# A change to a kernel

A Trainium2 kernel in raw Bass. Each change is traced through the code before it is run; then its result is given, and at the end why.

## The inputs

From the reference program:

~~~python
D_MODEL = 1024
BATCH = 1
SEQ = 256
DEPTH = 1
HEAD_DIM = 64
N_NSA_HEADS = 8
N_NSA_KV = 2
NSA_REP = N_NSA_HEADS // N_NSA_KV
N_FOX_HEADS = 4
N_SB_HEADS = 4
D_NSA = N_NSA_HEADS * HEAD_DIM
D_FOX = N_FOX_HEADS * HEAD_DIM
D_SB = N_SB_HEADS * HEAD_DIM
D_MIX = D_NSA + D_FOX + D_SB
N_NSA_BRANCH = 3
CMP_LEN = 32
CMP_STRIDE = 16
CMP_HIDDEN = 128
SEL_LEN = 64
SEL_TOPK = 16
WINDOW = 512
Q_BLOCK = 128
N_EXPERTS = 32
TOP_K = 4
D_EXPERT = D_MODEL
SWIGLU_LIMIT = 7.0
SWIGLU_ALPHA = 1.702
MOE_BLOCK = 256
DEEPNORM_ALPHA = (2 * DEPTH) ** 0.25
DEEPNORM_BETA = (8 * DEPTH) ** -0.25
LN_EPS = 1e-5
RMS_EPS = 1e-6
NEG_INF = -1e30
FORGET_BIAS_INIT = 3.0
COL_NSA_Q = D_NSA
COL_NSA_KV = N_NSA_BRANCH * 2 * N_NSA_KV * HEAD_DIM
COL_NSA_GATE = N_NSA_BRANCH * N_NSA_HEADS
COL_FOX_QKV = 3 * D_FOX
COL_FOX_F = N_FOX_HEADS
COL_SB_QKV = 3 * D_SB
OFF_NSA_KV = COL_NSA_Q
OFF_NSA_GATE = OFF_NSA_KV + COL_NSA_KV
OFF_FOX_QKV = OFF_NSA_GATE + COL_NSA_GATE
F32 = jnp.float32
~~~

The reference program's inputs, by name, type and shape:

~~~text
x: float32 [1, 256, 1024]
w_in: float32 [1, 1024, 2844]
b_in: float32 [1, 2844]
cmp_pos_k: float32 [1, 32, 64]
cmp_pos_v: float32 [1, 32, 64]
cmp_w1_k: float32 [1, 2048, 128]
cmp_w2_k: float32 [1, 128, 64]
cmp_w1_v: float32 [1, 2048, 128]
cmp_w2_v: float32 [1, 128, 64]
g_out: float32 [1, 1024]
w_out: float32 [1, 1024, 1024]
ln1_g: float32 [1, 1024]
ln1_b: float32 [1, 1024]
router_w: float32 [1, 1024, 32]
router_b: float32 [1, 32]
w_gate_up: float32 [1, 32, 1024, 2048]
b_gate_up: float32 [1, 32, 2048]
w_down: float32 [1, 32, 1024, 1024]
b_down: float32 [1, 32, 1024]
ln2_g: float32 [1, 1024]
ln2_b: float32 [1, 1024]
~~~

## The kernel

This version passes the check below. Parts that the changes do not touch are left out, as marked.

~~~python
from contextlib import ExitStack
import concourse.bass as bass
from concourse import mybir
ALU = mybir.AluOpType
ACT = mybir.ActivationFunctionType
AX = mybir.AxisListType
F32 = mybir.dt.float32
BF16 = mybir.dt.bfloat16
U32 = mybir.dt.uint32
I32 = mybir.dt.int32
P = 128
TOKENS = 256
TB = TOKENS // P
D = 1024
KT = D // P
DH = 64
CMP_LEN, CMP_STRIDE, CMP_BLOCKS = 32, 16, 16
N_EXPERTS = 32
TOP_K = 4
PAIRS = N_EXPERTS // 2
IN_ORDER = 3
# ... lines 22 to 24 left out
EXPERTS_PADDED = N_EXPERTS + 2
GU_CHUNKS = 4
DN_CHUNKS = 4
assert KT == 2 * GU_CHUNKS == 2 * DN_CHUNKS
ALPHA = 2.0 ** 0.25
# ... lines 30 to 33 left out
NOT_ROUTED = -4096.0
# ... lines 35 to 42 left out
def hybrid_layer(nc, x, w_in, b_in, pos_k, pos_v, w1_k, w2_k, w1_v, w2_v, g_out, w_out, ln1_g, ln1_b,
                 router_w, router_b, w_gu, b_gu, w_dn, b_dn, ln2_g, ln2_b, out):
    with ExitStack() as ctx:
        def sb(name, cols, dt=F32):
            return ctx.enter_context(nc.sbuf_tensor(name, [P, cols], dt))
# ... lines 48 to 69 left out
            def take(cols, **shape):
                a = region[:, at[0]:at[0] + cols]
                at[0] += cols
                if shape:
                    names = " ".join(shape)
                    a = a.rearrange(f"p ({names}) -> p {names}", **shape)
                return a
            return take
        X = sb("X", TB * D)
        x_sb = X[:, :].rearrange("p (b d) -> p b d", b=TB)
# ... lines 80 to 83 left out
        take = carver(S2[:, :])
        x1T = take(KT * TOKENS, k=KT, t=TOKENS)
# ... lines 86 to 89 left out
        rw = take(KT * N_EXPERTS, k=KT, e=N_EXPERTS)
        take = carver(S2[:, KT * TOKENS:])
# ... lines 92 to 94 left out
        take = carver(S2[:, :])
# ... lines 96 to 99 left out
        actT = take(512, c=4, s=P)
        ysb = take(1024, n=2, d=512)
# ... lines 102 to 109 left out
        CT = take(TB * P, b=TB, t=P)
        oh = take(TB * P, b=TB, s=P)
        sel = take(2 * SLOTS, e=2, s=SLOTS)
# ... lines 113 to 123 stand in the diff
        pidx = take(SLOTS)
        posm = take(EXPERTS_PADDED * TB, e=EXPERTS_PADDED, b=TB)
        wts = take(EXPERTS_PADDED * TB, e=EXPERTS_PADDED, b=TB)
        lg = take(TB * N_EXPERTS, b=TB, e=N_EXPERTS)
        msk = take(TB * N_EXPERTS, b=TB, e=N_EXPERTS)
# ... lines 129 to 131 left out
        rb = take(N_EXPERTS)
# ... lines 133 to 136 left out
        curx = take(2)
        xw = take(2)
        ecnt = take(2)
# ... lines 140 to 145 stand in the diff
        take = carver(reg_b)
        QUARTER = GU // GU_CHUNKS
        qn = take(4 * TOKENS, r=4, t=TOKENS)
# ... lines 149 to 153 left out
        take = carver(reg_b[:, QUARTER:])
# ... lines 155 to 164 left out
        take = carver(reg_b[:, QUARTER:QUARTER + 4096])
# ... lines 166 to 168 left out
        take = carver(reg_b[:, QUARTER + 4096:QUARTER + 4096 + 4 * 288])
# ... lines 170 to 172 left out
        take = carver(reg_b[:, kv2_at:QUARTER])
# ... lines 174 to 177 left out
        take = carver(S2[:, 5888:])
# ... lines 179 to 187 left out
        take = carver(reg_a[:, 0:GU // 2])
# ... lines 189 to 192 left out
        sp = [take(768) for _ in range(2)]
# ... lines 194 to 199 left out
        lgT = S2[:, 6400:6656].rearrange("p (b t) -> p b t", b=TB)
        take = take_b
# ... lines 202 to 217 left out
        PB = [ctx.enter_context(nc.psum_tensor(f"PB{i}", [P, 512], F32)) for i in range(8)]
# ... lines 219 to 227 left out
        s_gul = [[sem(f"s_gul{e}{c}") for c in range(GU_CHUNKS)] for e in range(2)]
        s_dnl = [[sem(f"s_dnl{e}{c}") for c in range(DN_CHUNKS)] for e in range(2)]
# ... lines 230 to 254 left out
        NU = len(units)
        NSA = 8
        op_order = [(0, b, h) for b in range(TB) for h in range(2)] + \
# ... lines 258 to 263 stand in the diff
        def need(eng, what):
            n, v = ready[what]
            eng.wait_ge(s[n], v)
        def chain(eng, name):
            n = [0]
            def link(ins):
                n[0] += 1
                ins.then_inc(s[name], 1)
                eng.wait_ge(s[name], n[0])
            return link
        @block.sync
        def _(sp_):
            sp = sp_
            sp.dma_start(x_sb, x[0].rearrange("(b p) d -> p b d", p=P)).then_inc(s["x_in"], 16)
# ... lines 278 to 288 left out
            def load_gu(i, par, c):
                kk = KT // GU_CHUNKS
                src = gu_v[2 * i + par] if isinstance(i, int) else gu_v[bass.ds(2 * i + par, 1)].rearrange("e p h m n -> (e p) h m n")
                sp.dma_start(gu_slot[par][:, kk * c:kk * c + kk, :], src[:, c // 2, 2 * (c % 2):2 * (c % 2) + 2, :]).then_inc(s_gul[par][c], 16)
# ... lines 293 to 296 left out
            def count_extra_blocks(e):
                n = sp.value_load(nx[0:1, e:e + 1] if isinstance(e, int) else nx[0:1, bass.ds(e, 1)], min_val=0, max_val=MAX_EXTRA)
                sp.reg_add(xcount, xcount, n)
# ... lines 300 to 313 left out
            for t, src in ((lng, ln1_g), (lnb, ln1_b)):
                sp.dma_start(t, src[0:1, :].broadcast_to([P, D])).then_inc(s["ln_ld"], 16)
# ... lines 316 to 332 left out
            sp.wait_ge(s["nx_ok"], 1)
            def next_gu(i, par):
                for c in range(GU_CHUNKS):
                    xc = use_by_extra_blocks(c)
                    sp.wait_ge(s["guc"], i * (2 * GU_CHUNKS) + (par * GU_CHUNKS + c + 1))
                    sp.wait_ge(s["xguc"], xc)
                    load_gu(i + 1, par, c)
            def next_dn(i, par):
                for c in range(DN_CHUNKS):
                    xc = use_by_extra_blocks(c)
                    sp.wait_ge(s["dn_used"], i * (2 * DN_CHUNKS) + (par * DN_CHUNKS + c + 1))
                    sp.wait_ge(s["xdnc"], xc)
                    load_dn(i + par, 1 - par, c)
            with sp.Fori(0, PAIRS - 1 - IN_ORDER) as i:
                for par in range(2):
# ... lines 348 to 358 stand in the diff
            sp.wait_ge(s["xguc"], use_by_extra_blocks(GU_CHUNKS - 1))
            for t, src in ((fg, ln2_g), (fb, ln2_b)):
                sp.dma_start(t, src[0:1, :].broadcast_to([P, D])).then_inc(s["ln2_ld"], 16)
# ... lines 362 to 367 left out
        @block.gpsimd
        def _(pool):
            link = chain(pool, "p_self")
# ... lines 371 to 376 stand in the diff
                        pattern=[[-1, P]], channel_multiplier=1))
            sel_op(out=causal[:, P:384], in_=causal[:, P:384], compare_op=ALU.is_ge, fill=MASKED, base=P,
                   pattern=[[-1, 256]], channel_multiplier=1).then_inc(s["tables"], 1)
            pool.iota(dist[:, 0:P], [[1, P]], base=0, channel_multiplier=-1,
                      allow_small_or_imprecise_dtypes=True).then_inc(s["tables"], 1)
            pool.iota(dist[:, P:384], [[1, 256]], base=-P, channel_multiplier=-1,
# ... lines 383 to 386 left out
            sel_op(out=le_ones[:, 0:P], in_=le_ones[:, 0:P], compare_op=ALU.is_ge, fill=0.0, base=0,
                   pattern=[[1, P]], channel_multiplier=-1).then_inc(s["tables"], 1)
            link(pool.memset(neg_ge, -1.0))
            sel_op(out=neg_ge, in_=neg_ge, compare_op=ALU.is_ge, fill=0.0, base=0,
                   pattern=[[-1, P]], channel_multiplier=1).then_inc(s["tables"], 1)
# ... lines 392 to 394 left out
            pool.tensor_scalar(pidx[32:64, :], pidx[32:64, :], -32.0, None, ALU.add).then_inc(s["tables"], 1)
            pool.wait_ge(s["tables"], 7)
            link(pool.memset(avail, 1.0))
            sel_op(out=avail[:, 0:1], in_=avail[:, 0:1], compare_op=ALU.is_ge, fill=0.0, base=-(CMP_LEN - 1),
                   pattern=[[0, 1]], channel_multiplier=1).then_inc(s["tables"], 1)
# ... lines 400 to 402 left out
            sel_op(out=before[:, 0:P], in_=before[:, 0:P], compare_op=ALU.is_ge, fill=0.0, base=-1,
                   pattern=[[1, P]], channel_multiplier=-1).then_inc(s["tables"], 1)
# ... lines 405 to 407 left out
            link(sel_op(out=vmask, in_=vmask, compare_op=ALU.is_ge, fill=0.0, base=0, pattern=[[-16, 8]],
                        channel_multiplier=1))
            sel_op(out=vmask, in_=vmask, compare_op=ALU.is_ge, fill=0.0, base=15, pattern=[[16, 8]],
                   channel_multiplier=-1).then_inc(s["masks"], 1)
            pool.memset(kcz, 0.0).then_inc(s["masks"], 1)
            link(pool.memset(cm, 0.0))
            sel_op(out=cm, in_=cm, compare_op=ALU.is_ge, fill=MASKED, base=-(CMP_LEN - 1),
                   pattern=[[P, TB], [-CMP_STRIDE, 16]], channel_multiplier=1).then_inc(s["masks"], 1)
            pool.wait_ge(s["proj"], NL)
            for t, base, fill in ((strict_add, 0.0, MASKED), (strict_01, 1.0, 0.0)):
                link(pool.memset(t, base))
                link(sel_op(out=first_keys(t), in_=first_keys(t), compare_op=ALU.is_ge, fill=fill, base=-1,
                            pattern=[[0, 2], [1, 256]], channel_multiplier=-1))
                sel_op(out=last_keys(t), in_=last_keys(t), compare_op=ALU.is_ge, fill=fill, base=-1,
                       pattern=[[0, 2], [1, P]], channel_multiplier=-1).then_inc(s["masks"], 1)
            for j in range(2):
# ... lines 424 to 426 left out
                pool.tensor_tensor(zm[j], zc[j], strict_add, ALU.add).then_inc(s["zmk"], 1)
# ... lines 428 to 440 left out
        def _(act):
# ... lines 442 to 482 left out
            act.activation(gs, gs, ACT.Exp, scale=-1.0).then_inc(s["g_exp"], 1)
# ... lines 484 to 486 left out
            act.activation(PcT, PB[4][:, 0:256], ACT.Copy).then_inc(s["csc"], 1)
# ... lines 488 to 496 left out
            def pta(u):
# ... lines 498 to 500 left out
                act.activation(PT[u % 2][:, 0:384], PB[4][:, 0:384], ACT.Copy).then_inc(s["pta"], 1)
            def squares(i):
                kind, r = o_order[i]
                last = {"nsa": 2 * r + 2, "fox": 9 + r, "sb": NU + 1 + r}[kind]
                act.wait_ge(s["pv"], last)
                ps = PB[6 + i % 2][:, 0:256]
                g = {"nsa": 0, "fox": 1, "sb": 2}[kind]
                first = r == 0
# ... lines 509 to 511 left out
                act.activation(oT[:, i, :], ps, ACT.Copy, scale=cols[:, G_OUT_COL + i:G_OUT_COL + i + 1]).then_inc(s["oscaled"], 1)
            for t in range(NSA + 3):
                if t < NSA:
                    exps(t)
                if t == 1:
                    act.wait_ge(s["pct"], 1)
                    act.activation(PcT, PB[5][:, 0:256], ACT.Copy).then_inc(s["pct_sb"], 1)
# ... lines 519 to 531 left out
            act.activation(y[:, 1, :], x_sb[:, 1, :], ACT.Copy, scale=ALPHA).then_inc(s["xa"], 1)
# ... lines 533 to 552 left out
            act.dma_start(bgu[32:32 + N_EXPERTS, 0:D], b_gu[0][:, D:2 * D]).then_inc(s["bgu_ld"], 16)
            for b in range(TB):
                for h in range(2):
                    act.wait_ge(s["x1t"], 2 * b + h + 1)
                    act.activation(x1T[:, 4 * h:4 * h + 4, P * b:P * b + P],
# ... lines 558 to 564 stand in the diff
                act.dma_start(ysb[32 * r:32 * r + 32, h, :], b_dn[0][:, 512 * h:512 * h + 512]).then_inc(s["bdn_ld"], 16)
            for b in range(TB):
                act.wait_ge(s["ract"], b + 1)
                act.activation(lg[:, b, :], lg[:, b, :], ACT.Exp).then_inc(s["rsum"], 1)
            def slots_to_sbuf(h, bank, n):
                act.wait_ge(s["ga"], n)
                act.activation(xg[:, 4 * h:4 * h + 4, :].rearrange("p k s -> p (k s)"), PB[bank][:, :], ACT.Copy)\
# ... lines 572 to 576 left out
            def extra_slots():
# ... lines 578 to 580 left out
                act.activation(xrows, PB[4][:, 0:256], ACT.Copy).then_inc(s["xgs"], 1)
                act.wait_ge(s["xgt"], xc)
                act.activation(yx[:, 0:KT * XSLOTS], PB[4][:, 256:512], ACT.Copy).then_inc(s["xxg"], 1)
# ... lines 584 to 594 left out
            def extra_outputs():
                act.wait_ge(s["xdnc"], act.snap(act.snap(xcount, min_val=0, max_val=96) * 4 + DN_CHUNKS, min_val=1, max_val=4 * 97))
                act.activation(yx, PB[6][:, :], ACT.Copy).then_inc(s["xyd"], 1)
# ... lines 598 to 600 left out
            def act_columns(bank, n):
                act.wait_ge(s["at"], n)
                act.activation(actT[:, :, :].rearrange("p c s -> p (c s)"), PB[bank][:, :], ACT.Copy)\
                   .then_inc(s["actT"], 1)
            def combine_weights(n):
                act.wait_ge(s["ct"], n)
                act.wait_ge(s["comb"], n)
                act.activation(CT[:, :, :].rearrange("p b t -> p (b t)"), PB[6][:, 0:256], ACT.Copy)\
                   .then_inc(s["ct_sb"], 1)
            def expert_output(e, n):
                act.wait_ge(s["dn_used"], n * DN_CHUNKS)
                act.activation(ysb[64 * e:64 * e + 64, 1, :], PB[7][64:128, :], ACT.Copy).then_inc(s["ysb_ok"], 1)
            def extra_blocks(t):
                n = act.value_load(nx[0:1, t:t + 1] if isinstance(t, int) else nx[0:1, bass.ds(t, 1)], min_val=0,
                                   max_val=MAX_EXTRA)
                with act.If(n > 0):
                    with act.Fori(0, n):
                        extra_slots()
                        extra_sigmoid()
                        extra_act_copy()
# ... lines 621 to 634 stand in the diff
                act_columns(5, 2 * i + 2)
                slots_to_sbuf(1, 4, 2 * i + 4)
                expert_output(1, 2 * i + 2)
                sigmoid(2 * i + 3)
# ... lines 639 to 658 stand in the diff
            def every_fourth(a, m):
                return a.rearrange("p (q m) -> p m q", m=4)[:, m, :]
            def mm(o, l, r, start, stop):
                return mm_(o, l, r, start=start, stop=stop, skip_group_check=True)
            pe.wait_ge(s["cst"], 1)
            for n in (4, 4, 1):
                mm(PB[7][:, 0:P * n], ident, ident.unsqueeze(1).broadcast_to([P, n, P]), True, True)
            pe.wait_ge(s["x_in"], 16)
            for b4 in range(4):
                for k in (2 * b4, 2 * b4 + 1):
                    for b in range(TB):
                        ins = tr(PB[b4][:, (k % 2) * 256 + P * b:(k % 2) * 256 + P * b + P],
                                 x_sb[:, b, P * k:P * k + P], ident)
                ins.then_inc(s["xt_ps"], 1)
            pe.wait_ge(s["rows_ld"], 16 * 8)
            tr(PB[7][:, 0:N_ROWS], rows[0:N_ROWS, :], ident[0:N_ROWS, 0:N_ROWS]).then_inc(s["rows_ps"], 1)
            pe.wait_ge(s["xt_sb"], 4)
# ... lines 676 to 681 stand in the diff
                grp = fdict[base][2] if base in fdict else toks[base][3]
                pe.wait_ge(s_win[grp], 16)
                if n >= NL:
# ... lines 685 to 688 left out
                for k in range(KT):
                    if base in fdict:
                        c = fdict[base][1]
# ... lines 692 to 747 left out
            def transposes(u):
                pe.wait_ge(s["scaled"], u + 1)
                l = L[u % 3]
                for h in range(2):
# ... lines 752 to 759 left out
                    tr(PB[4 + h][:, 256:384], l[:, 384 + 256 * h:512 + 256 * h], ident).then_inc(s["pts"], 1)
            def values(u):
# ... lines 762 to 768 left out
                for h in range(2):
# ... lines 770 to 772 left out
                    first = kind == "fox" or (kind == "sel" and r % 2 == 0)
# ... lines 774 to 846 left out
            def out_project(n):
# ... lines 848 to 850 left out
                if n >= 6:
                    pe.wait_ge(s["ymix"], n - 4)
# ... lines 853 to 882 left out
            pe.wait_ge(s["ymix"], 1)
# ... lines 884 to 892 left out
            out_project(5)
            group_squares(2)
            for n in range(6, 12):
# ... lines 896 to 904 stand in the diff
                        pe.wait_ge(s["ymix"], 12)
                    for k in range(4):
                        ins = tr(PB[x1t_bank(b, h)][:, P * k:P * k + P],
                                 x_sb[:, b, P * (4 * h + k):P * (4 * h + k) + P], ident)
                        if k < 2:
                            ins.then_inc(s[("xguc", "xdnc")[k]], 1)
                    ins.then_inc(s["x1t"], 1)
                if b == 0:
                    pe.wait_ge(s["ymix"], 11)
                stay_busy(PB[3], 1)
                for k in range(KT):
# ... lines 916 to 935 stand in the diff
                        ins = mm(PB[bank][:, P * k:P * k + P], x_sb[:, b, P * (4 * h + k):P * (4 * h + k) + P],
                                 oh[:, b, :], k == 0 and b == 0, b == TB - 1)
                if k == 3:
                    ins.then_inc(s["ga"], 1)
            def combine(parts=range(4)):
                for n in parts:
                    b, h = n // 2, n % 2
                    ins = mm(acc(b, h)[:, :], CT[:, b, :], ysb[:, h, :], False, False)
                if n == 3:
                    ins.then_inc(s["comb"], 1)
            def gate_up_chunk(c, e):
                for k in range(2 * c, 2 * c + 2):
                    for n in range(4):
                        ins = mm(PB[4 + n // 2][64 * (n % 2):64 * (n % 2) + 64, :], xg[:, k, 64 * e:64 * e + 64],
                                 gu_slot[e][:, k, 512 * n:512 * n + 512], k == 0, False)
                return ins
# ... lines 952 to 957 left out
            def gate_up_bias(e):
                for n in range(4):
                    r = 32 * (n // 2)
                    ins = mm(PB[4 + n // 2][64 * (n % 2):64 * (n % 2) + 64, :], sel[r:r + 32, e, :],
                             bgu[r:r + 32, 512 * (n % 2):512 * (n % 2) + 512], False, True)
                return ins
# ... lines 964 to 968 left out
            def gate_up(e, loaded, n):
                for c in range(GU_CHUNKS):
                    pe.wait_ge(s_gul[e][c], 16 * loaded)
                    gate_up_chunk(c, e).then_inc(s["guc"], 1)
                pe.wait_ge(s["oht"], n)
                gate_up_bias(e).then_inc(s["gu"], 1)
            def down_chunk(c):
                for k in range(2 * c, 2 * c + 2):
                    for h in range(2):
                        ins = mm(PB[7][64 * h:64 * h + 64, :], actT[:, k % 4, 64 * (k // 4):64 * (k // 4) + 64],
                                 dn_slot[:, k, 512 * h:512 * h + 512], k == 0, k == KT - 1)
                return ins
            def extra_down_chunk(c):
                for k in range(2 * c, 2 * c + 2):
                    for h in range(2):
                        r = 64 * h + 32 * (k % 2)
# ... lines 985 to 998 stand in the diff
                    ins = tr(PB[5][:, P * c:P * c + P], every_fourth(act_sb, c), ident)
                ins.then_inc(s["at"], 1)
            def weight_transposes():
                for b in range(TB):
                    ins = tr(PB[6][:, P * b:P * b + P], ohw[:, b, :], ident)
                ins.then_inc(s["ct"], 1)
            pe.wait_ge(s["ohs"], 1)
            gather(0, 6)
            gather(1, 7)
# ... lines 1008 to 1020 stand in the diff
            def extra_gather():
                pe.reg_add(xcount, xcount, 1)
                xc = pe.snap(xcount, min_val=1, max_val=96)
                pe.wait_ge(s["xoh"], xc)
                for b in range(TB):
                    for q in range(4):
                        ins = mm(PB[4][32 * q:32 * q + 32, 0:256], ohx[:, b, :], x_sb[:, b, 256 * q:256 * q + 256],
# ... lines 1028 to 1043 left out
            def extra_combine():
                xc = pe.snap(xcount, min_val=1, max_val=96)
                pe.wait_ge(s["xyd"], xc)
                for b in range(TB):
                    for h in range(2):
                        mm(acc(b, h)[:, :], CTx[64 * h:64 * h + 64, b, :], yx[64 * h:64 * h + 64, :], False, False)
            def extra_blocks(e, loaded, t, activated, slots_copied, outputs_copied):
                count = pe.value_load(nx[0:1, t:t + 1] if isinstance(t, int) else nx[0:1, bass.ds(t, 1)], min_val=0,
                                      max_val=MAX_EXTRA)
                with pe.If(count > 0):
                    with pe.Fori(0, count):
                        pe.wait_ge(s["act"], activated)
                        pe.wait_ge(s["xg_ok"], slots_copied)
                        extra_gather()
                        for c in range(GU_CHUNKS):
# ... lines 1059 to 1066 stand in the diff
                        pe.wait_ge(s["xactT"], xc)
                        for c in range(DN_CHUNKS):
                            pe.wait_ge(s_dnl[e][c], 16 * loaded)
# ... lines 1070 to 1087 stand in the diff
                gather(0, 6)
                extra_blocks(1, i + 1, 2 * i + 1, 2 * i + 2, 2 * i + 3, 2 * i + 1)
                act_transposes(2 * i + 2)
                gather(1, 4)
                down(1, i + 1, 2 * i + 2)
# ... lines 1093 to 1139 stand in the diff
            link = chain(dve, "v_self")
            ts, tt, stt, cp = dve.tensor_scalar, dve.tensor_tensor, dve.scalar_tensor_tensor, dve.tensor_copy
            dve.wait_ge(s["tables"], 3)
            dve.wait_ge(s["cst"], 1)
            link(tt(fold2, ident[:, 0:64], ident[:, 64:128], ALU.add))
            tt(fold, fold2[:, 0:32], fold2[:, 32:64], ALU.add).then_inc(s["foldok"], 1)
            for r in range(4):
                for g in range(2):
                    stt(alibi[:, 2 * r + g, :], dist, slope(4 * g + r), causal, ALU.mult, ALU.add)
            for b in (0, 2):
                dve.wait_ge(s["xt_ps"], b + 1)
                cp(xT[:, 2 * b:2 * b + 2, :].rearrange("p k t -> p (k t)"), PB[b][:, :]).then_inc(s["xt_sb"], 1)
            dve.wait_ge(s["rows_ps"], 1)
            cp(cols, PB[7][:, 0:N_ROWS]).then_inc(s["kvp_ok"], 1)
# ... lines 1154 to 1156 left out
            def evict(n):
# ... lines 1158 to 1162 left out
                base = name.split(".")[0]
# ... lines 1164 to 1186 left out
            ts(gs, V[:, :, V_GATE:V_GATE + 24], -80.0, None, ALU.max).then_inc(s["g_in"], 1)
            dve.wait_ge(s["hid"], 1)
            cp(hx, PB[4][:, 0:P]).then_inc(s["hid"], 1)
# ... lines 1190 to 1202 left out
            tt(hu, h2, ha, ALU.mult).then_inc(s["hid_dve"], 1)
# ... lines 1204 to 1214 left out
            tt(VCZ, PB[7][:, 0:DH].unsqueeze(1).broadcast_to([P, 8, DH]),
               vmask.unsqueeze(2).broadcast_to([P, 8, DH]), ALU.mult).then_inc(s["kcv_sb"], 1)
# ... lines 1217 to 1221 left out
            tt(Lc3, Lc3, cmx.unsqueeze(2).broadcast_to([P, 16, 16]), ALU.subtract).then_inc(s["cexp_in"], 1)
            evict(11)
            def compressed_probabilities():
# ... lines 1225 to 1232 left out
                tt(Lc3, Lc3, csm.unsqueeze(2).broadcast_to([P, 16, 16]), ALU.mult).then_inc(s["pc"], 1)
            def ttr(u):
# ... lines 1235 to 1247 left out
                ts(nmx[u % 3], m, -1.0, None, ALU.mult).then_inc(s["ttr"], 1)
            def scale(u):
# ... lines 1250 to 1273 left out
            for t in range(NSA + 3):
# ... lines 1275 to 1286 left out
                if t == 7:
                    dve.wait_ge(s["lf_act"], 1)
                    stt(lf, V[:, :, V_F:V_F + 4], 0.0, lt, ALU.min, ALU.subtract).then_inc(s["logf"], 1)
                    dve.wait_ge(s["logf"], 1)
                    for b in range(TB):
                        cp(lfb[:, b, :, :], lf[:, b, :].unsqueeze(2).broadcast_to([P, 4, P])).then_inc(s["logf"], 1)
                if t == NSA + 1:
                    dve.wait_ge(s["clq"], 1)
                    cp(ncq.rearrange("p b h -> p (b h)"), PB[3][:, 0:8]).then_inc(s["clq_sb"], 1)
# ... lines 1296 to 1304 left out
            def copy_sb_scores(j):
                dve.wait_ge(s["zs"], j + 1)
                cp(zc[j][:, 0:384], PB[0][:, 0:384])
                cp(zc[j][:, 384:768], PB[1][:, 0:384]).then_inc(s["zcp"], 1)
            def softplus(j):
# ... lines 1310 to 1312 left out
                tt(sp[j], sp[j], strict_01, ALU.mult).then_inc(s["spm"], 1)
# ... lines 1314 to 1333 left out
            def mean_square(g):
                dve.wait_ge(s["ssqm"], 2 * g + 2)
                ts(rms[:, 2 * g:2 * g + 2], PB[0][:, 2 * g:2 * g + 2], 1.0 / (512, 256, 256)[g], RMS_EPS, ALU.mult,
                   ALU.add).then_inc(s["rms_in"], 1)
            def add_mixed(n):
# ... lines 1339 to 1341 left out
                if n > 0:
                    dve.wait_ge(s["ymix"], n)
                yh = y[:, b, 512 * h:512 * h + 512]
                stt(yh, PB[op_bank[n]][:, :], rms[:, 2 * g + b:2 * g + b + 1], yh, ALU.mult, ALU.add)\
                    .then_inc(s["ymix"], 1)
            mean_square(0)
            dve.wait_ge(s["xa"], 1)
# ... lines 1349 to 1364 left out
            def norm(v, b, n, g, bt, dst, loaded, place=lambda a: a, view=lambda a: a):
                o = 24 + 4 * b
                link(dve.bn_aggr(st[:, o:o + 2], st[:, 12 * b:12 * b + 12]))
                ts(st[:, o + 1:o + 2], st[:, o + 1:o + 2], LN_EPS, None, ALU.add).then_inc(s["lnstat"], 1)
                dve.wait_ge(s[loaded], 48 if loaded == "ln_ld" else 32)
# ... lines 1370 to 1374 left out
                for h in range(2):
                    c = slice(512 * h, 512 * h + 512)
                    yield stt(place(dst[:, b, c]), view(v[:, b, c]), st[:, o + 2:o + 3], view(bt[:, c]), ALU.mult, ALU.add)
            for b in range(TB):
                for n in ((6,), (8, 9, 10))[b]:
                    add_mixed(n)
                dve.wait_ge(s["ymix"], (7, 11)[b])
                link(half_stats(y, b, 0))
                add_mixed((7, 11)[b])
                dve.wait_ge(s["ymix"], (8, 12)[b])
                link(half_stats(y, b, 1))
                for ins in norm(y, b, b + 1, lng, lnb, x_sb, "ln_ld", by_rows, in_order):
# ... lines 1387 to 1393 stand in the diff
                link(tt(oh4[:, b, :, :], iota_s[:, 0:N_EXPERTS].unsqueeze(2).broadcast_to([P, N_EXPERTS, 4]),
                        idx4f[:, 4 * b:4 * b + 4].unsqueeze(1).broadcast_to([P, N_EXPERTS, 4]), ALU.is_equal))
                dve.tensor_reduce(msk[:, b, :], oh4[:, b, :, :], AX.X, ALU.add).then_inc(s["route"], 1)
                ts(lg[:, b, :], lg[:, b, :], m8[:, b, 0:1], None, ALU.subtract).then_inc(s["ract"], 1)
            dve.wait_ge(s["x1ok"], 2 * TB)
# ... lines 1399 to 1417 stand in the diff
                dst = nx[:, 0:N_EXPERTS] if j == MAX_EXTRA - 1 else n_sum[j % 2]
                ins = stt(dst, count, float(SLOTS + XSLOTS * j), n_sum[(j - 1) % 2], ALU.is_gt, ALU.add)
                if j < MAX_EXTRA - 1:
                    link(ins)
            ins.then_inc(s["nx_ok"], 1)
            for b in range(TB):
                dve.wait_ge(s["rsum"], b + 1)
                link(dve.tensor_tensor_reduce(lg[:, b, :], lg[:, b, :], msk[:, b, :], 1.0, 0.0, ALU.mult, ALU.add,
# ... lines 1426 to 1433 left out
            def one_hots(step):
# ... lines 1435 to 1440 left out
                ins.then_inc(s["ohs"], 1)
            def expert_rows(e):
                ts(sel[:, e, :], pidx, ecnt[:, e:e + 1], None, ALU.is_equal).then_inc(s["oht"], 1)
            def next_expert_rows(e, n):
                ts(ecnt[:, e:e + 1], ecnt[:, e:e + 1], 2.0, None, ALU.add).then_inc(s["cse"], 1)
# ... lines 1446 to 1454 left out
            def activations(gate, up, rows, a, g_ok, clip, sig, done, count):
                g, u, a = gt[0:rows, :], ut[0:rows, :], a[0:rows, :]
                ts(g, gate, LIMIT, None, ALU.min).then_inc(s[g_ok], 1)
                ts(u, up, LIMIT, -LIMIT, ALU.min, ALU.max).then_inc(s[clip], 1)
                dve.wait_ge(s[clip], count)
                dve.wait_ge(s[sig], count)
                stt(a, u, 1.0, a, ALU.add, ALU.mult).then_inc(s[done], 1)
# ... lines 1462 to 1465 left out
            def extra_one_hots():
# ... lines 1467 to 1471 left out
                ts(curx, curx, -float(XSLOTS), None, ALU.add).then_inc(s["xcur"], 1)
# ... lines 1473 to 1485 left out
            def expert_activations(n):
                dve.wait_ge(s["gu"], n)
                activations(PB[4][:, :], PB[5][:, :], P, act_sb, "g_ok", "clip", "sig", "act", n)
            def expert_output(e, n):
                dve.wait_ge(s["dn_used"], n * DN_CHUNKS)
                cp(ysb[64 * e:64 * e + 64, 0, :], PB[7][0:64, :]).then_inc(s["ysb_dv"], 1)
# ... lines 1492 to 1494 left out
            def first_extra_slots(t):
                at = (lambda a: a[:, t:t + 1, :]) if isinstance(t, int) else (lambda a: a[:, bass.ds(t, 1), :])
                n = extra_count(t)
                with dve.If(n > 0):
                    ts(curx, at(posm).rearrange("p e b -> p (e b)"), -float(SLOTS - XSLOTS), None, ALU.add)
                    cp(xw, at(wts).rearrange("p e b -> p (e b)")).then_inc(s["xin"], 1)
# ... lines 1501 to 1503 left out
            def extra_blocks(t, activations_done):
                n = extra_count(t)
                with dve.If(n > 0):
                    extra_activations(activations_done)
                dve.nop()
                with dve.If(n > 1):
                    with dve.Fori(1, n):
                        extra_one_hots()
                        extra_activations(activations_done)
                dve.nop()
            def next_one_hots(i):
                cp(curp, posm[:, 2:4, :].rearrange("p e b -> p (e b)") if isinstance(i, int) else
                   posm[:, bass.ds(2 * i + 2, 2), :].rearrange("p e b -> p (e b)"))
                cp(curw, wts[:, 2:4, :].rearrange("p e b -> p (e b)") if isinstance(i, int) else
                   wts[:, bass.ds(2 * i + 2, 2), :].rearrange("p e b -> p (e b)")).then_inc(s["cur"], 1)
                dve.wait_ge(s["cur"], i + 1)
                dve.wait_ge(s["ct"], i + 1)
                dve.wait_ge(s["ga"], 2 * i + 2)
                one_hots(1)
            first_extra_slots(0)
# ... lines 1524 to 1531 stand in the diff
                extra_blocks(2 * i + 1, 2 * i + 2)
                expert_output(1, 2 * i + 2)
                first_extra_slots(2 * i + 2)
                expert_activations(2 * i + 3)
# ... lines 1536 to 1553 stand in the diff
                    dve.wait_ge(s["comb"], PAIRS + 1 + 2 * b + h)
                    ins = dve.bn_stats(st[:, 12 * b + 6 * h:12 * b + 6 * h + 6], PB[2 * b + h][:, :])
                link(ins)
                link(dve.bn_aggr(st[:, o:o + 2], st[:, 12 * b:12 * b + 12]))
                ts(st[:, o + 1:o + 2], st[:, o + 1:o + 2], LN_EPS, None, ALU.add).then_inc(s["lnstat"], 1)
            dve.wait_ge(s["ln2_ld"], 32)
            for b in range(TB):
# ... lines 1561 to 1566 left out
                for h in range(2):
                    c = slice(512 * h, 512 * h + 512)
                    stt(yf[:, b, c], yf[:, b, c], st[:, o + 2:o + 3], fb[:, c], ALU.mult, ALU.add).then_inc(s["fout"], 1)
# ... lines 1570 to 1590 left out
~~~

## The check

Each version is built for the chip and then run in the instruction-level simulator with its race detector on. The run must end, and the outputs must be finite and agree with the reference within bounds. A version can fail by a data race, a semaphore race, a deadlock, NaN or inf, wrong values, a read of memory that it has not written, or a refusal by the build. The simulator fills memory that was never written with NaN and refuses most reads of bytes that still belong to an earlier tile.

## Change 1, to the kernel above

~~~diff
--- before.py
+++ after.py
@@ -113,11 +113,9 @@
         yf = S2[:, 0:TB * D].rearrange("p (b d) -> p b d", b=TB)
         take = carver(reg_a)
         fg, fb = take(D), take(D)
-        x_plain = take(TB * D, b=TB, d=D)
-        y_last = take(512)
-        CT_last = take(TB * P, b=TB, t=P)
-        ohw_last = take(TB * P, b=TB, s=P)
-        K = sb("K", 1202)
+        y_30, y_31 = take(512), take(512)
+        CT_swap = take(TB * P, b=TB, t=P)
+        K = sb("K", 1330)
         take = carver(K[:, :])
         ident = take(P)
         iota_s = take(SLOTS)
@@ -140,6 +138,7 @@
         row1 = take(16)
         before = take(2 * P)
         fold = take(N_EXPERTS)
+        ident_alpha = take(P)
         idx8 = sb("idx8", TB * 8, U32)
         nx = sb("nx", EXPERTS_PADDED, I32)
         idx4f = sb("idx4f", TB * 4)
@@ -258,6 +257,7 @@
                    [(g, b, h) for b in range(TB) for g in (1, 2) for h in range(2)]
         op_bank = [7] + [1 + n % 5 for n in range(len(op_order) - 1)]
         x1t_bank = lambda b, h: (6, 4)[b] + h
+        router_bank = (6, 4)
         op_k = ((0, 1, 2, 3), (4, 5), (6, 7))
         o_order = [("nsa", r) for r in range(4)] + [("fox", 0), ("fox", 1), ("sb", 0), ("sb", 1)]
         o_index = {k: i for i, k in enumerate(o_order)}
@@ -348,11 +348,18 @@
                     count_extra_blocks(2 * i + par)
                     next_gu(i, par)
                     next_dn(i, par)
-            with sp.Fori(PAIRS - 1 - IN_ORDER, PAIRS - 1) as i:
+            with sp.Fori(PAIRS - 1 - IN_ORDER, PAIRS - 2) as i:
                 for par in range(2):
                     count_extra_blocks(2 * i + par)
                     next_dn(i, par)
                     next_gu(i, par)
+            last = PAIRS - 2
+            count_extra_blocks(2 * last)
+            next_dn(last, 0)
+            next_gu(last, 0)
+            count_extra_blocks(2 * last + 1)
+            next_gu(last, 1)
+            next_dn(last, 1)
             count_extra_blocks(N_EXPERTS - 2)
             next_dn(PAIRS - 1, 0)
             sp.wait_ge(s["guc"], (N_EXPERTS - 1) * GU_CHUNKS)
@@ -371,6 +378,9 @@
             sel_op = pool.affine_select
             link(pool.memset(ident, 0.0))
             sel_op(out=ident, in_=ident, compare_op=ALU.not_equal, fill=1.0, base=0, pattern=[[-1, P]],
+                   channel_multiplier=1).then_inc(s["cst"], 1)
+            link(pool.memset(ident_alpha, 0.0))
+            sel_op(out=ident_alpha, in_=ident_alpha, compare_op=ALU.not_equal, fill=ALPHA, base=0, pattern=[[-1, P]],
                    channel_multiplier=1).then_inc(s["cst"], 1)
             link(pool.memset(causal, 0.0))
             link(sel_op(out=causal[:, 0:P], in_=causal[:, 0:P], compare_op=ALU.is_ge, fill=MASKED, base=0,
@@ -558,7 +568,7 @@
                                    PB[x1t_bank(b, h)][:, :].rearrange("p (k t) -> p k t", k=4), ACT.Copy)\
                        .then_inc(s["x1tsb"], 1)
                 act.wait_ge(s["lgp"], b + 1)
-                act.activation(lgT[:, b, :], PB[b][:, 0:P], ACT.Copy).then_inc(s["lgc"], 1)
+                act.activation(lgT[:, b, :], PB[router_bank[b]][:, 0:P], ACT.Copy).then_inc(s["lgc"], 1)
             act.wait_ge(s["x1ok"], 2 * TB)
             for r in range(4):
                 h = r % 2
@@ -621,14 +631,14 @@
                         extra_outputs()
                 act.nop()
             act.wait_ge(s["wt_ps"], 1)
-            act.activation(CT[:, 0, :], PB[1][:, 0:P], ACT.Copy).then_inc(s["ysb_ok"], 1)
+            act.activation(CT[:, 0, :], PB[7][:, 0:P], ACT.Copy).then_inc(s["ysb_ok"], 1)
             sigmoid(1)
             act.wait_ge(s["nx_ok"], 1)
             extra_blocks(0)
             act_columns(5, 1)
             combine_weights(1)
-            expert_output(0, 1)
             with act.Fori(0, PAIRS - 1) as i:
+                expert_output(0, 2 * i + 1)
                 sigmoid(2 * i + 2)
                 slots_to_sbuf(0, 6, 2 * i + 3)
                 extra_blocks(2 * i + 1)
@@ -639,20 +649,17 @@
                 extra_blocks(2 * i + 2)
                 act_columns(5, 2 * i + 3)
                 combine_weights(i + 2)
-                expert_output(0, 2 * i + 3)
-            for b in range(TB):
-                for h in range(2):
-                    c = slice(512 * h, 512 * h + 512)
-                    act.activation(x_plain[:, b, c].rearrange("p (q m) -> p q m", q=P),
-                                   x_sb[:, b, c].rearrange("p (m q) -> p q m", q=P), ACT.Copy, scale=ALPHA)\
-                       .then_inc(s["xa"], 1)
-            act.wait_ge(s["ct"], PAIRS + 1)
-            act.activation(CT_last[:, :, :].rearrange("p b t -> p (b t)"), PB[6][:, 0:256], ACT.Copy).then_inc(s["ct_sb"], 1)
+            act.wait_ge(s["ct_sb"], PAIRS)
+            for e in range(2):
+                act.activation(CT_swap[64 - 64 * e:128 - 64 * e, :, :], CT[64 * e:64 * e + 64, :, :], ACT.Copy)\
+                   .then_inc(s["ct_sb"], 1)
             sigmoid(N_EXPERTS)
+            act.wait_ge(s["dn_used"], (N_EXPERTS - 1) * DN_CHUNKS)
+            act.activation(y_30[64:128, :], PB[7][64:128, :], ACT.Copy).then_inc(s["ysb_ok"], 1)
             act_columns(5, N_EXPERTS)
             extra_blocks(N_EXPERTS - 1)
             act.wait_ge(s["dn_used"], N_EXPERTS * DN_CHUNKS)
-            act.activation(y_last[64:128, :], PB[7][64:128, :], ACT.Copy).then_inc(s["ysb_ok"], 1)
+            act.activation(y_31[64:128, :], PB[7][64:128, :], ACT.Copy).then_inc(s["ysb_ok"], 1)
         @block.tensor
         def _(pe):
             mm_, tr = pe.matmul, pe.transpose
@@ -676,6 +683,10 @@
             def stay_busy(bank, n):
                 for _ in range(n):
                     mm(bank[:, 0:2 * P], ident, before, True, True)
+            acc = lambda b, h: PB[2 * b + h]
+            def residual(b, h):
+                mm(acc(b, h)[:, :].rearrange("p (q m) -> p q m", m=4), ident_alpha,
+                   x_sb[:, b, 512 * h:512 * h + 512].rearrange("p (m q) -> p q m", m=4), True, False)
             def project(n):
                 name = outputs[n]
                 base = name.split(".")[0]
@@ -896,9 +907,12 @@
                 out_project(n)
             pe.wait_ge(s["ln_ld"], 48)
             pe.wait_ge(s["foldok"], 1)
+            pe.wait_ge(s["cst"], 2)
             for b in range(TB):
                 if b == 1:
-                    stay_busy(PB[3], 5)
+                    residual(0, 0)
+                    residual(0, 1)
+                    stay_busy(PB[3], 1)
                 for h in range(2):
                     pe.wait_ge(s["x1ok"], 2 * b + h + 1)
                     if b == 1 and h == 0:
@@ -916,20 +930,19 @@
                     if k % 4 == 0:
                         pe.wait_ge(s["x1tsb"], 2 * b + k // 4 + 1)
                     q = 32 * (k % 4)
-                    ins = mm(PB[b][q:q + 32, 0:P], rw[:, k, :], x1T[:, k, P * b:P * b + P], k < 4, k >= 4)
+                    ins = mm(PB[router_bank[b]][q:q + 32, 0:P], rw[:, k, :], x1T[:, k, P * b:P * b + P], k < 4, k >= 4)
                 ins.then_inc(s["lgp"], 1)
                 pe.wait_ge(s["lgc"], b + 1)
-                mm(PB[b][:, 256:256 + N_EXPERTS], lgT[:, b, :], fold, True, True).then_inc(s["lgt"], 1)
+                mm(PB[router_bank[b]][:, 256:256 + N_EXPERTS], lgT[:, b, :], fold, True, True).then_inc(s["lgt"], 1)
             pe.wait_ge(s["route"], 1)
-            mm(PB[2][:, 0:32], before[:, 0:P], msk[:, 0, :], True, False)
-            mm(PB[2][:, 32:64], before[:, P:256], msk[:, 0, :], False, False)
-            mm(PB[2][:, 64:96], before[:, P:256], msk[:, 0, :], False, False)
-            stay_busy(PB[3], 2)
+            mm(PB[5][:, 0:32], before[:, 0:P], msk[:, 0, :], True, False)
+            mm(PB[5][:, 32:64], before[:, P:256], msk[:, 0, :], False, False)
+            mm(PB[5][:, 64:96], before[:, P:256], msk[:, 0, :], False, False)
+            residual(1, 0)
             pe.wait_ge(s["route"], 2)
-            mm(PB[2][:, 32:64], before[:, 0:P], msk[:, 1, :], False, False)
-            mm(PB[2][:, 64:96], before[:, P:256], msk[:, 1, :], False, True).then_inc(s["cntp"], 1)
-            stay_busy(PB[3], 2)
-            acc = lambda b, h: PB[2 * b + h]
+            mm(PB[5][:, 32:64], before[:, 0:P], msk[:, 1, :], False, False)
+            mm(PB[5][:, 64:96], before[:, P:256], msk[:, 1, :], False, True).then_inc(s["cntp"], 1)
+            residual(1, 1)
             def gather(h, bank, parts=range(4)):
                 for k in parts:
                     for b in range(TB):
@@ -985,14 +998,18 @@
                         ins = mm(PB[6][r:r + 32, :], actTx[:, k % 4, 32 * (k // 4):32 * (k // 4) + 32],
                                  dn_slot[:, k, 512 * h:512 * h + 512], k < 2, k >= KT - 2)
                 return ins
-            def down(e, loaded, n, first=False):
+            def outputs_of_30(b):
+                for h in range(2):
+                    mm(acc(b, h)[:, :], (CT, CT_swap)[h][64 * h:64 * h + 64, b, :], y_30[64 * h:64 * h + 64, :], False, False)
+            def down(e, loaded, n):
                 pe.wait_ge(s["actT"], n)
-                if not first:
-                    pe.wait_ge(s["ysb_ok"], n)
-                    pe.wait_ge(s["ysb_dv"], n - 1)
+                pe.wait_ge(s["ysb_ok"], n)
+                pe.wait_ge(s["ysb_dv"], n)
                 for c in range(DN_CHUNKS):
                     pe.wait_ge(s_dnl[e][c], 16 * loaded)
                     down_chunk(c).then_inc(s["dn_used"], 1)
+                    if isinstance(n, int) and n == N_EXPERTS and c < TB:
+                        outputs_of_30(c)
             def act_transposes(n):
                 pe.wait_ge(s["act"], n)
                 for c in range(4):
@@ -1008,13 +1025,12 @@
             def expert_weight_transposes():
                 pe.wait_ge(s["wts_ok"], 1)
                 for r in range(4):
-                    ins = mm(PB[1][32 * r:32 * r + 32, 0:P], lg[:, r // 2, :], ident, True, True)
+                    ins = mm(PB[7][32 * r:32 * r + 32, 0:P], lg[:, r // 2, :], ident, True, True)
                 ins.then_inc(s["wt_ps"], 1)
             def expert_biases():
-                pe.wait_ge(s["nx_ok"], 1)
                 for r in range(4):
                     b, h = r // 2, r % 2
-                    ins = mm(acc(b, h)[:, :], CT[32 * r:32 * r + 32, 0, :], ysb[32 * r:32 * r + 32, h, :], True, False)
+                    ins = mm(acc(b, h)[:, :], CT[32 * r:32 * r + 32, 0, :], ysb[32 * r:32 * r + 32, h, :], False, False)
                 ins.then_inc(s["comb"], 1)
             xcount = pe.alloc_register("pe_extra_blocks")
             pe.reg_mov(xcount, 0)
@@ -1059,8 +1075,7 @@
                             extra_gate_up_chunk(c, e).then_inc(s["xguc"], 1)
                         extra_gate_up_bias(e).then_inc(s["xgu"], 1)
                         pe.wait_ge(s["ysb_ok"], outputs_copied + 1)
-                        if not (isinstance(outputs_copied, int) and outputs_copied == 0):
-                            pe.wait_ge(s["ysb_dv"], outputs_copied)
+                        pe.wait_ge(s["ysb_dv"], outputs_copied + 1)
                         extra_act_transposes()
                         xc = pe.snap(xcount, min_val=1, max_val=96)
                         pe.wait_ge(s["xctd"], xc)
@@ -1070,18 +1085,19 @@
                             extra_down_chunk(c).then_inc(s["xdnc"], 1)
                         extra_combine()
                 pe.nop()
-            expert_weight_transposes()
             pe.wait_ge(s["xg_ok"], 2)
             pe.wait_ge(s["bgu_ld"], 32)
+            pe.wait_ge(s["nx_ok"], 1)
             gate_up(0, 1, 1)
+            expert_weight_transposes()
             pe.wait_ge(s["ysb_ok"], 1)
             pe.wait_ge(s["bdn_ld"], 64)
             expert_biases()
             extra_blocks(0, 1, 0, 1, 2, 0)
             act_transposes(1)
             weight_transposes()
-            down(0, 1, 1, first=True)
             with pe.Fori(0, PAIRS - 1) as i:
+                down(0, i + 1, 2 * i + 1)
                 gate_up(1, i + 1, 2 * i + 2)
                 pe.wait_ge(s["ohs"], i + 2)
                 pe.wait_ge(s["ct_sb"], i + 1)
@@ -1093,47 +1109,23 @@
                 pe.wait_ge(s["xg_ok"], 2 * i + 4)
                 gate_up(0, i + 2, 2 * i + 3)
                 pe.wait_ge(s["ysb_ok"], 2 * i + 3)
-                pe.wait_ge(s["ysb_dv"], 2 * i + 2)
+                pe.wait_ge(s["ysb_dv"], 2 * i + 3)
                 combine(range(3))
                 extra_blocks(0, i + 2, 2 * i + 2, 2 * i + 3, 2 * i + 4, 2 * i + 2)
                 act_transposes(2 * i + 3)
                 weight_transposes()
                 combine(range(3, 4))
-                down(0, i + 2, 2 * i + 3)
-            def outputs_of_30(b):
-                for h in range(2):
-                    mm(acc(b, h)[:, :], CT[0:64, b, :], ysb[0:64, h, :], False, False)
-            def last_weight_transposes():
-                pe.wait_ge(s["ohs"], PAIRS + 2)
-                pe.wait_ge(s["ct_sb"], PAIRS)
-                for b in range(TB):
-                    ins = tr(PB[6][:, P * b:P * b + P], ohw_last[:, b, :], ident)
-                ins.then_inc(s["ct"], 1)
-            for c in range(GU_CHUNKS):
-                pe.wait_ge(s_gul[1][c], 16 * PAIRS)
-                gate_up_chunk(c, 1).then_inc(s["guc"], 1)
-                if c == 0:
-                    pe.wait_ge(s["ysb_ok"], N_EXPERTS)
-                    pe.wait_ge(s["ysb_dv"], N_EXPERTS - 1)
-                if c < 2:
-                    outputs_of_30(c)
-                if c == 2:
-                    last_weight_transposes()
-            pe.wait_ge(s["oht"], N_EXPERTS)
-            gate_up_bias(1).then_inc(s["gu"], 1)
-            pe.wait_ge(s["xa"], 1 + 2 * TB)
+            gate_up(1, PAIRS, N_EXPERTS)
+            down(0, PAIRS, N_EXPERTS - 1)
+            act_transposes(N_EXPERTS)
+            extra_blocks(1, PAIRS, N_EXPERTS - 1, N_EXPERTS, 2 * PAIRS, N_EXPERTS - 1)
+            pe.wait_ge(s["ct_sb"], PAIRS + 2)
+            down(1, PAIRS, N_EXPERTS)
+            pe.wait_ge(s["ysb_ok"], N_EXPERTS + 1)
+            pe.wait_ge(s["ysb_dv"], N_EXPERTS + 1)
             for b in range(TB):
                 for h in range(2):
-                    mm(acc(b, h)[:, :], ident, x_plain[:, b, 512 * h:512 * h + 512], False, False)
-            pe.wait_ge(s["ct_sb"], PAIRS + 1)
-            act_transposes(N_EXPERTS)
-            extra_blocks(1, PAIRS, N_EXPERTS - 1, N_EXPERTS, 2 * PAIRS, N_EXPERTS - 1)
-            down(1, PAIRS, N_EXPERTS)
-            pe.wait_ge(s["ysb_ok"], N_EXPERTS + 1)
-            pe.wait_ge(s["ysb_dv"], N_EXPERTS)
-            for b in range(TB):
-                for h in range(2):
-                    mm(acc(b, h)[:, :], CT_last[64 * h:64 * h + 64, b, :], y_last[64 * h:64 * h + 64, :], False, True)\
+                    mm(acc(b, h)[:, :], (CT_swap, CT)[h][64 * h:64 * h + 64, b, :], y_31[64 * h:64 * h + 64, :], False, True)\
                         .then_inc(s["comb"], 1)
         @block.vector
         def _(dve):
@@ -1387,7 +1379,7 @@
                     ins.then_inc(s["x1ok"], 1)
             def route(b):
                 dve.wait_ge(s["lgt"], b + 1)
-                link(tt(lg[:, b, :], PB[b][:, 256:256 + N_EXPERTS], rb, ALU.add))
+                link(tt(lg[:, b, :], PB[router_bank[b]][:, 256:256 + N_EXPERTS], rb, ALU.add))
                 link(dve.max(m8[:, b, :], lg[:, b, :]))
                 link(dve.max_index(idx8[:, 8 * b:8 * b + 8], m8[:, b, :], lg[:, b, :]))
                 link(cp(idx4f[:, 4 * b:4 * b + 4], idx8[:, 8 * b:8 * b + 4]))
@@ -1399,19 +1391,19 @@
             route(0)
             dve.memset(posm[:, N_EXPERTS:, :], NOT_ROUTED)
             dve.memset(wts[:, N_EXPERTS:, :], 0.0)
-            dve.memset(ecnt[:, 0:1], 0.0)
+            dve.memset(ecnt[:, 0:1], 0.0).then_inc(s["ysb_dv"], 1)
             link(dve.memset(ecnt[:, 1:2], 1.0))
             route(1)
             dve.wait_ge(s["cntp"], 1)
             dve.wait_ge(s["route"], 2)
             pm = posm[:, 0:N_EXPERTS, :].rearrange("p e b -> p b e")
-            link(stt(pm, PB[2][:, 0:2 * N_EXPERTS].rearrange("p (b e) -> p b e", b=TB), -NOT_ROUTED, msk, ALU.add, ALU.mult))
+            link(stt(pm, PB[5][:, 0:2 * N_EXPERTS].rearrange("p (b e) -> p b e", b=TB), -NOT_ROUTED, msk, ALU.add, ALU.mult))
             ts(pm, pm, NOT_ROUTED, None, ALU.add).then_inc(s["routed"], 1)
             dve.wait_ge(s["routed"], 1)
             tt(oh.rearrange("p b (e s) -> p b e s", e=2), iota_s.unsqueeze(1).unsqueeze(1).broadcast_to([P, TB, 2, SLOTS]),
                posm[:, 0:2, :].rearrange("p e b -> p b e").unsqueeze(3).broadcast_to([P, TB, 2, SLOTS]), ALU.is_equal)\
                 .then_inc(s["ohs"], 1)
-            count = PB[2][:, 64:96]
+            count = PB[5][:, 64:96]
             n_sum = [oh4[:, 0, 8 * j:8 * j + 8, :].rearrange("p e k -> p (e k)") for j in range(2)]
             link(ts(n_sum[0], count, float(SLOTS), None, ALU.is_gt))
             for j in range(1, MAX_EXTRA):
@@ -1524,8 +1516,8 @@
             expert_activations(1)
             extra_blocks(0, 1)
             next_one_hots(0)
-            expert_output(0, 1)
             with dve.Fori(0, PAIRS - 1) as i:
+                expert_output(0, 2 * i + 1)
                 first_extra_slots(2 * i + 1)
                 expert_activations(2 * i + 2)
                 next_expert_rows(0, 2 * i + 1)
@@ -1536,18 +1528,14 @@
                 next_expert_rows(1, 2 * i + 2)
                 extra_blocks(2 * i + 2, 2 * i + 3)
                 next_one_hots(i + 1)
-                expert_output(0, 2 * i + 3)
             t = N_EXPERTS - 1
-            for b in range(TB):
-                for j in range(2):
-                    ins = ts(ohw_last[:, b, 64 * j:64 * j + 64], iota_s, posm[:, t, b:b + 1], wts[:, t, b:b + 1], ALU.is_equal,
-                             ALU.mult)
-            ins.then_inc(s["ohs"], 1)
             first_extra_slots(t)
             expert_activations(N_EXPERTS)
+            dve.wait_ge(s["dn_used"], (N_EXPERTS - 1) * DN_CHUNKS)
+            cp(y_30[0:64, :], PB[7][0:64, :]).then_inc(s["ysb_dv"], 1)
             extra_blocks(t, N_EXPERTS)
             dve.wait_ge(s["dn_used"], N_EXPERTS * DN_CHUNKS)
-            cp(y_last[0:64, :], PB[7][0:64, :]).then_inc(s["ysb_dv"], 1)
+            cp(y_31[0:64, :], PB[7][0:64, :]).then_inc(s["ysb_dv"], 1)
             for b in range(TB):
                 o = 24 + 4 * b
                 for h in range(2):
~~~

### Trace

1. The diff, hunk by hunk.
 - reg_a carve: `y_30`, `y_31` and `CT_swap` replace `x_plain`, `y_last`, `CT_last`, `ohw_last`. K grows 1202 to 1330.
 - `ident_alpha` added. `router_bank = (6, 4)`.
 - SP: last pair of the second Fori peeled, with `next_gu(last, 1)` before `next_dn(last, 1)`.
 - Pool: builds `ident_alpha`, `cst` reaches 2.
 - ACT: lgT read from PB[6]/PB[4], expert weights from PB[7]. `expert_output(0, ..)` moves to the loop head. The tail writes `CT_swap`, `y_30`, `y_31`.
 - PE: `residual` opens PB[0..3]. Counts move from PB[2] to PB[5]. `down` waits `ysb_dv` n, and its call moves to the loop head. The tail is reordered.
 - DVE: banks follow, a memset increments `ysb_dv`, and the tail writes `y_30`, `y_31`.

2. K grows by 128 fp32 columns, and `ident_alpha = take(P)` takes exactly 128. `ident_alpha` is written by memset (linked) and affine_select, and PE waits `cst` 2 before `residual`. Older waits on `cst` 1 still follow the select of ident, which is issued first on the same Pool queue. Closed.

3. SP peel: pairs 12 and 13 in the Fori, 14 by hand, where it was 12, 13, 14. At par 1, `next_gu(14,1)` waits `guc` 14*8+8 = 120. The PE loop reaches that at i=14, since 1 + 2*15 = 31 gate_ups give 124. Then `next_dn(14,1)` waits `dn_used` 120, which is 30 downs, also reached in the loop. No cycle is seen.

4. Router banks. For b=0 the router writes PB[6] after `x1tsb` 1, when ACT has read PB[6]. For b=1 it writes PB[4] after `x1tsb` 3. The fold product goes to columns 256:288 after `lgc`. DVE reads it in `route(b)` before `ohs`, and the gather into PB[6] waits `ohs` 1. Closed.

5. Counts in PB[5]. `x1tsb` 4 is waited at b=1, k=4, so ACT has finished with PB[5]. The first count matmul starts the group and clears the bank's bits; columns 32:96 then overwrite and later add. No other start hits PB[5] before `cntp`. DVE reads `count` until `nx_ok`, and PE now waits `nx_ok` before `gate_up(0, 1, 1)`. Closed.

6. `residual` values. The output view `(q m)` with m=4 is in plain order, and the source view `(m q)` has q stride 1 and m stride 128. This is the same permutation that the removed `x_plain` copy made, with ALPHA now in the stationary diagonal. It covers all 512 columns with start True, so `expert_biases` with start False adds. Correct as arithmetic.

7. Is PB[1] free when `residual(0, 1)` starts? `op_bank[11]` is 1 + 10 % 5 = 1, so out-projection 11 lies in PB[1]. Its reader is DVE `add_mixed(11)`, which raises `ymix` to 12. PE's waits before the residual are `x1ok` 2, `ymix` 11, `x1tsb` 2 and `lgc` 1. `ymix` 11 covers only `add_mixed(10)`. The waits on `x1ok` 3 and `ymix` 12 stand after the two residual calls.
   DVE raises `x1ok` 2 in its b=0 trip, before `add_mixed(8)` to `add_mixed(11)`. The printed ACT loop waits only `x1t` and `lgp`. ACT lines 533 to 552 are left out and could in principle carry an order. No printed line does. So `residual(0, 1)` overwrites PB[1] against the read in `add_mixed(11)` with nothing printed between them. PB[0] has its last shown read in `mean_square`, earlier in DVE's queue than `add_mixed(6)`, if all three groups are done by then; those lines are partly left out.

8. PB[7] for expert weights: `xg_ok` 2 means that ACT has emptied the gather there. ACT reads PB[7] into CT and raises `ysb_ok` to 1, which `down(0,1,1)` waits for. `sigmoid(1)` comes after that copy, but PE issues the transposes without needing it. Closed.

9. Counts. `ysb_ok`: 1 from CT, then two per trip, so 31 after 15 trips, 32 with `y_30`, 33 with `y_31`. `ysb_dv`: 1 from the memset, then 31, 32, 33. Loop `down(0, i+1, 2i+1)` waits 1, 15, 29 at i = 0, 7, 14; tail downs wait 31 and 32; the end waits 33. `comb` is 1 + 15 = 16, and the final four give 17 to 20, matching DVE's `PAIRS + 1 + 2 * b + h`. `ct_sb` is 16 plus 2, matching `PAIRS + 2`. No deadlock.

10. Tail operands. `CT_swap[64:128]` holds CT[0:64] and `CT_swap[0:64]` holds CT[64:128]. `outputs_of_30` pairs CT[0:64] with y_30[0:64], and CT_swap[64:128] with y_30[64:128]. The y_31 products use CT_swap[0:64] and CT[64:128]. Each pair starts on equal partitions and selects the right expert. The buffers end at column 3328 of reg_a, behind fg and fb. ACT reaches them after `at` 31, so PE has finished expert 30's gate-up there.

11. The moved `down`. Before, the loop ended with `down(0, i + 2, 2 * i + 3)`, whose `pe.wait_ge(s["actT"], n)` preceded the next gate_up. In the new loop, `down(0, i+1, 2i+1)` still precedes `gate_up(1, ..)`, so trips 0 to 14 keep that wait.
    In the tail the order is `gate_up(1, PAIRS, N_EXPERTS)`, then `down(0, PAIRS, N_EXPERTS - 1)`. What guards PB[5]? At i=14, `act_transposes(31)` writes PB[5] and increments `at` to 31. ACT then runs `act_columns(5, 31)`, reading all of PB[5], and increments `actT` to 31. PE goes on with `weight_transposes()` and `combine(range(3, 4))`, neither of which waits, and then with the tail gate_up.

12. Inside that gate_up the only wait before the first chunk is `s_gul[1][0]` >= 256. It comes from SP's load of expert 31, gated by `guc`, `xguc` and counts of earlier experts. None of these follows from `actT` 31. The chunk's n = 2 and 3 matmuls write PB[5] with start True at k=0. The wait on `actT` 31 is in `down`, one call later, and `oht` is waited only before the bias. The functions are printed whole, so this is not a matter of a left-out line.
    PE therefore writes PB[5] while ACT may still be reading it. The Trainium skill's PSUM page says that a TensorE write and a ScalarE read of one bank and quadrant must be separated by a semaphore, and that an overlap is a collision. The copy could also pick up gate-up sums in place of the activations.

13. PB[4] at the same point: DVE read it before `act` 31, which `act_transposes(31)` waited for. PB[7] in the tail is guarded by `ysb_ok` and `ysb_dv`. Only PB[5] is exposed there.

14. Weighing. Counts, operands and layout hold. Two PSUM accesses lack an order: PB[1] between `residual(0, 1)` and `add_mixed(11)`, met first in the run but with some ACT lines unseen, and PB[5] between the tail `gate_up` and `act_columns(5, 31)`, where all deciding lines are printed. Both are of one kind, so the race detector is expected to report a data race on PSUM before any value is compared.

Verdict before the run: it fails with a data race (chance of passing: 6 in 100).

### Result

The version failed with a data race.

~~~text
PsumBankConflict: PSUM bank conflict (core 0): PE WRITE(PB1) and the earlier DVE READ(PB1) both use PSUM bank 1, partitions 0-31, and nothing orders them: the earlier instruction is DVE instruction #278 and engine PE is only synchronized with DVE instructions through #276.
Prior Instruction I-3468 : DVE TensorScalarPtr wait:S[s_ymix]>=11 out=[dt.float32@S2_set+3584:[[6656, 128], [1, 512]]] in=[dt.float32@PB1_set:[[512, 128], [1, 512]], dt.float32@K_set+861:[[1330, 128], [1, 1]], dt.float32@S2_set+3584:[[6656, 128], [1, 512]]] op0=AluOpType.mult reverse0=False op1=AluOpType.add reverse1=False apply_transpose=False is_tensor_scalar_addr=False is_scalar_tensor_tensor=True is_tensor_tensor_scan=False negate_second_output=False  update:S[s_ymix]++1
Current Instruction I-2139 :  PE Matmult out=[dt.float32@PB1_set:[[512, 128], [1, 512]]] in=[dt.float32@X_set+512:[[2048, 128], [1, 128], [128, 4]], dt.float32@K_set+1190:[[1330, 128], [1, 128]]] start_tensor_calc=True stop_tensor_calc=False tile_size=(128, 128) tile_position=(0, 0) 
~~~

## Trying a fix

Step 7 found it. PE's I-2139, with start set and source X+512, is `residual(0, 1)` into PB1; DVE's I-3468, instruction #278, is `add_mixed(11)`, and PE is ordered only through #276. Its `ymix` 12 must come first. Steps 11 and 12 found the same slip in PB[5], where `actT` 31 is missing.

~~~diff
--- before.py
+++ after.py
@@ -912,4 +912,5 @@
                 if b == 1:
                     residual(0, 0)
+                    pe.wait_ge(s["ymix"], 12)
                     residual(0, 1)
                     stay_busy(PB[3], 1)
@@ -1116,4 +1117,5 @@
                 weight_transposes()
                 combine(range(3, 4))
+            pe.wait_ge(s["actT"], N_EXPERTS - 1)
             gate_up(1, PAIRS, N_EXPERTS)
             down(0, PAIRS, N_EXPERTS - 1)
~~~

Both waits stand directly before the exposed writes. `ymix` 12 needs only out-projections that PE has already issued, and `actT` 31 needs only the transposes raised by `at` 31, so neither closes a cycle. No count or space changes. The tail's other banks and the moved `ysb_dv` counts recount cleanly. What remains is a fault hidden behind the first one, likely in a left-out line on extra blocks or carving. Chance of passing: 82 in 100.

The patched version passed the check.

The run confirms that the patched version passes; it was not run on a chip. The patch cures the `PB[1]` fault and leaves `residual(0, 0)` free to start early. The `actT` hunk was not tested alone. Both uses of "only" in the forecast are false: `add_mixed(11)` also follows DVE's b=0 norm, and `act_columns(5, 2 * i + 3)` also follows ACT's `extra_blocks(2 * i + 2)`. The later `ymix` 12 wait is now redundant.

## Why change 1 failed

By the Trainium skill's PSUM page, accesses of two engines to one bank and quadrant need a semaphore between them. In the passing kernel only `stay_busy(PB[3], 5)` stood there, and `PB[1]` was first rewritten by the router of b=1, after the `ymix` 12 wait. A chip would be harmed if PE's write came before the end of DVE's read: a collision with wrong reads where the two overlap, or a projection overwritten before DVE has read it.

The trace in hindsight. Step 7 decided it, with the right bank, reader and missing count. It allowed that unseen ACT lines might carry an order; the message settles that none does. Its remark on `PB[0]` also rested on left-out lines, and the message does not touch it. The second fault, of steps 11 and 12, was not reached by the failing run. In the passing kernel the `actT` 31 wait in the loop's last `down` protected `PB[5]`. The patched version has that wait again, directly before the tail `gate_up`. That this fault alone would fail is likely, not run.

To carry over. When an accumulation is opened earlier in a PSUM bank, or a call that carried a wait is moved past a writer of a bank, find the last accesses of the bank by other engines and check that a wait above the new first write, directly or through another engine, orders the write after them.
